# A change to a kernel

A Trainium2 kernel in raw Bass for eight cores. Each change is traced through the code before it is run; then its result is given, and at the end why.

## The inputs

From the reference program:

~~~python
D_MODEL = 2048
BATCH = 1
SEQ = 256
DEPTH = 1
MLA_HEADS = 8
MLA_NOPE = 128
MLA_ROPE = 64
MLA_QK = MLA_NOPE + MLA_ROPE
MLA_V = 128
MLA_Q_RANK = 768
MLA_KV_RANK = 512
MLA_WIDTH = MLA_HEADS * MLA_V
ROPE_THETA = 10000.0
Q_BLOCK = 128
MOBA_HEADS = 8
MOBA_HEAD_DIM = 128
MOBA_WIDTH = MOBA_HEADS * MOBA_HEAD_DIM
MOBA_BLOCK = 256
MOBA_TOPK = 3
MOBA_Q_CHUNK = 16
MIX_WIDTH = MLA_WIDTH + MOBA_WIDTH
IN_SPLITS = [MLA_Q_RANK, MLA_KV_RANK, MLA_ROPE, MOBA_WIDTH, MOBA_WIDTH, MOBA_WIDTH]
IN_COLS = sum(IN_SPLITS)
PEER_HEADS = 8
PEER_NKEYS = 128
PEER_EXPERTS = PEER_NKEYS * PEER_NKEYS
PEER_DKEY = 256
PEER_TOPK = 16
PEER_TOKEN_CHUNK = 128
EPS = 1e-6
NEG = -1e30
kernel_name = 'hymba_mla_moba_peer_layer'
_drawn_inputs = setup_inputs
def setup_inputs(seed: int = 0) -> dict:
    key = jax.random.key(seed)
    ks = jax.random.split(key, 22)
    L = DEPTH
    def nrm(k, shape, scale):
        return jax.random.normal(k, shape, jnp.float32) * scale
    def gain(k, shape):
        return 1.0 + 0.02 * jax.random.normal(k, shape, jnp.float32)
    return {
        'x': nrm(ks[0], (BATCH, SEQ, D_MODEL), 1.0),
        'c': nrm(ks[1], (BATCH, D_MODEL), 1.0),
        'w_ada': nrm(ks[2], (L, D_MODEL, 6 * D_MODEL), 0.5 * D_MODEL ** -0.5),
        'b_ada': nrm(ks[3], (L, 6 * D_MODEL), 0.01),
        'g_pre_mix': gain(ks[4], (L, D_MODEL)),
        'w_in': nrm(ks[5], (L, D_MODEL, IN_COLS), D_MODEL ** -0.5),
        'g_q_lat': gain(ks[6], (L, MLA_Q_RANK)),
        'w_uq': nrm(ks[7], (L, MLA_Q_RANK, MLA_HEADS * MLA_QK), MLA_Q_RANK ** -0.5),
        'g_kv_lat': gain(ks[8], (L, MLA_KV_RANK)),
        'w_ukv': nrm(ks[9], (L, MLA_KV_RANK, MLA_HEADS * (MLA_NOPE + MLA_V)), MLA_KV_RANK ** -0.5),
        'g_out_mla': gain(ks[10], (L, MLA_WIDTH)),
        'g_out_moba': gain(ks[11], (L, MOBA_WIDTH)),
        'w_out': nrm(ks[12], (L, MIX_WIDTH, D_MODEL), MIX_WIDTH ** -0.5),
        'g_post_mix': gain(ks[13], (L, D_MODEL)),
        'g_pre_ffn': gain(ks[14], (L, D_MODEL)),
        'w_peer_q': nrm(ks[15], (L, D_MODEL, PEER_HEADS * PEER_DKEY), D_MODEL ** -0.5),
        'sub_keys_1': nrm(ks[16], (L, PEER_HEADS, PEER_NKEYS, PEER_DKEY // 2), (PEER_DKEY // 2) ** -0.5),
        'sub_keys_2': nrm(ks[17], (L, PEER_HEADS, PEER_NKEYS, PEER_DKEY // 2), (PEER_DKEY // 2) ** -0.5),
        'u_experts': nrm(ks[18], (L, PEER_EXPERTS, D_MODEL), D_MODEL ** -0.5),
        'v_experts': nrm(ks[19], (L, PEER_EXPERTS, D_MODEL), (PEER_HEADS * PEER_TOPK) ** -0.5),
        'g_post_ffn': gain(ks[20], (L, D_MODEL)),
    }
def setup_inputs(seed=0):
    import zlib
    import numpy as np
    out = dict(_drawn_inputs(seed))
    spreads = {}
    factors = {'g_q_lat': 4.474, 'g_post_ffn': 8.0}
    for name, (base, spread) in spreads.items():
        noise = np.random.default_rng([zlib.crc32(name.encode()), seed]).standard_normal(out[name].shape)
        drawn = base * np.exp(spread * noise) if base else spread * noise
        out[name] = __import__('jax').numpy.asarray(drawn.astype(out[name].dtype))
    for name, factor in factors.items():
        out[name] = (out[name] * factor).astype(out[name].dtype)
    return out
~~~

## The kernel

This version passes the check below. Parts that the changes do not touch are left out, as marked.

~~~python
from contextlib import ExitStack
import numpy as np
import concourse.bass as bass
from concourse import mybir
CORES = 8
P = 128
D = 2048
T = 256
OWN = T // CORES
KD = D // P
QR, KVR, ROPE, HD, MH = 768, 512, 64, 128, 8
KQ, KKV = QR // P, KVR // P
HW = MH * HD
NK, PH, PK = 128, 8, 16
EXPERTS = NK * NK
HS = P // OWN
LISTS = 2 * PH // HS
HR = PH // HS
CB = 512
CC = CB // P
EPS = 1e-6
BIG = -1e30
WRING = 4
RING = 4
SLOT = 2 * D
ROWS = 8
QUARTERS = 4
QC = KD // QUARTERS
QW = 2 * QC * P
QT = KD // 4
WT = KD // 2
G_GATE1, G_SHIFT2, G_SCALE2 = QUARTERS, QUARTERS + 1, QUARTERS + 2
ADA_TILES = QUARTERS * QT + 3 * WT
ADA_AT = (28, 34, 36, 38)
G2_RING = 1
MULTI = 5
MULTI_AT = (0, 1, 8, 15, 22)
OUTSIDE = float(2 ** 20)
AHEAD = 2
# ... lines 40 to 42 left out
ACT = mybir.ActivationFunctionType
ALU = mybir.AluOpType
AX = mybir.AxisListType.X
C_ID, C_ROT, C_SUM, C_IOTA = 0, 128, 192, 320
C_SLOPE = 336
C_REL = C_SLOPE + 8
C_LOADED = C_REL + T
C_BIAS = (C_LOADED, C_LOADED + T, C_REL)
C_COS, C_SIN = C_LOADED + 2 * T, C_LOADED + 4 * T
C_PICK = C_SIN + 2 * T
R_GATE1, R_OM, R_SHIFT2, R_SCALE2, R_PF, R_GATE2, R_OF, R_ALL = range(8)
C_ALL = C_PICK + R_ALL * OWN
V_C, V_B, V_PM, V_Q, V_KV, V_ATT, V_ALL = 0, 16, 48, 64, 70, 74, 90
STREAM = (("p1", KD // 2, 2 * (KVR + ROPE + HW)), ("p2", KD, 2 * HW + QR), ("uq", KQ // 2, 2 * MH * (HD + ROPE)),
          ("uk", 1, MH * KVR), ("uv", 1, KKV * HW), ("out", KD // 2, SLOT), ("pq", KD // 2, SLOT),
          ("sub", 1, 2 * PH * NK), ("gate2", KD // 2 - G2_RING, SLOT))
FIRST, END, TILES = {}, {}, []
# ... lines 60 to 62 left out
    END[_name] = len(TILES)
HALVES = ((slice(0, P // 2), slice(P // 2, P)), (slice(P // 2, P), slice(0, P // 2)))
# ... lines 65 to 71 left out
def v_row(n):
    q = n % ROWS
    return 2 * ((END["gate2"] - WRING + q // 2) % WRING) + q % 2
def ada_group(n):
    if n < QUARTERS * QT:
        return n // QT, n % QT, KD // QT, QW
    g, i = divmod(n - QUARTERS * QT, WT)
    return QUARTERS + g, i, KD // WT, D
def ada_done(n):
    g, i, rows, _ = ada_group(n)
    return KD * g + rows * (i + 1)
def places(core):
    return (core * OWN + np.arange(T)) % T
def turns(core):
    half = ROPE // 2
    inv = (np.float32(10000.0) ** (-np.arange(half, dtype=np.float32) / np.float32(half))).astype(np.float32)
    ang = (places(core).astype(np.float32)[:, None] * inv[None, :]).astype(np.float32)
    return np.ascontiguousarray(np.stack([np.tile(f(ang).T.astype(np.float32), (2, 1)) for f in (np.cos, np.sin)], 1))
def tables(core):
# ... lines 91 to 96 left out
    t[:, C_SUM:C_SUM + P] = np.tile(np.eye(OWN, dtype=np.float32), (HS, HS))
# ... lines 98 to 103 left out
    t[:, C_REL:C_REL + T] = np.tile((places(core)[None, :] - q).astype(np.float32), (HS, 1))
    return t
def build(nc, args, out):
    base = -(-nc.sbuf_base // 64) * 64
    def at(name, off, shape, dt=F32):
        return nc.alloc_sbuf_tensor_at(name, shape, dt, offset=base + off)
# ... lines 110 to 127 left out
    stage = at("stage", z + 16384, [P, CB])
    t1 = at("t1", z, [P, CB])
    h2 = at("h2", z + 2048, [P, CB])
# ... lines 131 to 168 left out
    om = at("om", z + 13312, [P, CB])
    pf = at("pf", z + 15360, [P, CB])
    sc2 = at("sc2", z + 17408, [P, CB])
# ... lines 172 to 181 left out
    x1 = at("x1", z + 3456, [P, CB])
    oT = at("oT", z + 5504, [P, 2 * MH, OWN])
# ... lines 184 to 198 left out
    q_ss, o_ss, y_ss, n_ss, f_ss = (small[:, a:b] for a, b in ((80, 81), (82, 84), (84, 85), (85, 86), (86, 87)))
    q_r, o_r, y_r, n_r, f_r = (small[:, a:b] for a, b in ((88, 89), (90, 92), (92, 93), (93, 94), (94, 95)))
    S_Q, S_O, S_Y, S_N, S_F = 128, 130, 132, 133, 134
    rkv = rx[:, 0:T]
# ... lines 203 to 218 left out
    with ExitStack() as ctx:
        ps = ctx.enter_context(nc.psum_tensor("ps", [P, 8, 512], F32))
        def sem(name):
            return ctx.enter_context(nc.semaphore(name))
# ... lines 223 to 227 left out
        v_full = [sem(f"v_full{q}") for q in range(ROWS)]
        w_used, ada_used, ones_ok, c_exp, c_ok = map(sem, ("w_used", "ada_used", "ones_ok", "c_exp", "c_ok"))
        x_sq, x_mm, x_aff, x_root, xr_ok, h_ok = map(sem, ("x_sq", "x_mm", "x_aff", "x_root", "xr_ok", "h_ok"))
        mod_mm, mod_ok, gate1_ev, gate1_mm = map(sem, ("mod_mm", "mod_ok", "gate1_ev", "gate1_mm"))
        p1_ev, kv_sq, kv_mm, kv_aff, kv_root, kv_ok = map(sem, ("p1_ev", "kv_sq", "kv_mm", "kv_aff", "kv_root", "kv_ok"))
        q_sq, q_ev, q_mm, q_aff, q_root, q_ok, mv_ev = map(sem, ("q_sq", "q_ev", "q_mm", "q_aff", "q_root", "q_ok", "mv_ev"))
# ... lines 234 to 238 left out
        ol_mm, ol_ev, o_sq, o_mm, o_aff, o_root, o_nrm, ot_mm, o_ok, sel_ok, csb_ok = map(sem, (
            "ol_mm", "ol_ev", "o_sq", "o_mm", "o_aff", "o_root", "o_nrm", "ot_mm", "o_ok", "sel_ok", "csb_ok"))
        wide_mm, wide_ev = sem("wide_mm"), sem("wide_ev")
        y_sq, y_mm, y_aff, y_root, x1_ok = map(sem, ("y_sq", "y_mm", "y_aff", "y_root", "x1_ok"))
        n_sq, n_mm, n_aff, n_root = map(sem, ("n_sq", "n_mm", "n_aff", "n_root"))
        h2_ok, h2t_mm, h2t_ev, hb_part, hb_rest = map(sem, ("h2_ok", "h2t_mm", "h2t_ev", "hb_part", "hb_rest"))
        pq_ev, pqt_mm, pqt_ev, key_ev, r_peak, r_exp, idx_ok = map(sem, (
            "pq_ev", "pqt_mm", "pqt_ev", "key_ev", "r_peak", "r_exp", "idx_ok"))
# ... lines 247 to 257 left out
        def w_tile(m):
            return wring[:, m % WRING, :]
        turn = cst[0:ROPE, C_COS:C_COS + 4 * T].rearrange("p (f s t) -> p f s t", f=2, s=2)
        def flat(tile):
            return tile.rearrange("p a b -> p (a b)")
        def per_chunk(cols, n=KD, t=OWN):
            return cols.unsqueeze(2).to_broadcast([P, n, t])
        def per_token(row, n=KD, t=OWN):
            return row.unsqueeze(1).to_broadcast([P, n, t])
        def block_rows(j):
            return slice(j * OWN, (j + 1) * OWN)
        @block.sync
        def _(sp):
# ... lines 271 to 274 left out
            for m, (name, i, width) in enumerate(TILES):
                if m >= WRING:
                    sp.wait_ge(w_used, m - WRING + 1)
                i += G2_RING if name == "gate2" else 0
                sp.dma_start(w_tile(m)[:, 0:width], args[f"w_{name}"][i]).then_inc(w_full[m % WRING], 16)
# ... lines 280 to 285 left out
        def _(pool):
# ... lines 287 to 291 left out
            def gather(table, n, own, multi, row, full):
                kind, i = UNITS[n]
                index = own[:, i:i + 1] if kind == "own" else multi[:, i:i + 1]
                pool.indirect_dma_start(row, None, args[table], bass.IndirectOffsetOnAxis(ap=index, axis=0),
                                        bounds_check=EXPERTS - 1, oob_is_err=False).then_inc(full, 16)
            def gather_u(n):
                if n >= ROWS:
                    kind, i = UNITS[n - ROWS]
                    if kind == "own":
                        pool.wait_ge(u_dot, 2 * (i + 1))
                    else:
                        pool.wait_ge(tr_mm, CC * (i + 1))
                gather("u_experts", n, idx, idx_m, u_rows[:, n % ROWS, :], u_full[n % ROWS])
            def gather_v(n):
                if n >= ROWS:
                    pool.wait_ge(v_mm, n - ROWS + 1)
                elif n < ROWS - 2:
                    pool.wait_ge(w_used, END["gate2"] - WRING + n // 2 + 1)
                else:
                    pool.wait_ge(g2_mm, 1)
                gather("v_experts", n, idx_v, idx_mv, v_rows[:, v_row(n), :], v_full[n % ROWS])
# ... lines 313 to 326 left out
        def _(pe):
            mm = nc.tensor.matmul
            def w_wait(m):
                pe.wait_ge(w_full[m % WRING], 16 * (m // WRING + 1))
            def mod_sum(g):
                pe.wait_ge(ada_used, KD * (g + 1))
                for m in range(2 * QC):
                    c0 = 2 * QC * g + m
                    last = mm(ps[:, 7, c0:c0 + 1], acc[:, g % 2, m * P:(m + 1) * P], ones[:, 0:1], start=True, stop=True)
                last.then_inc(mod_mm, 1)
            pe.wait_ge(ones_ok, 1)
            pe.wait_ge(x_sq, 1)
# ... lines 339 to 343 left out
            for c in range(CC):
                last = nc.tensor.transpose(ps[:, 1, c * P:(c + 1) * P], stage[:, c * P:(c + 1) * P], ident)
            last.then_inc(own_mm, 1)
            pe.wait_ge(x_aff, 1)
            pe.wait_ge(own_ev, 1)
            for k in range(KD):
# ... lines 350 to 364 left out
                if k % 2:
                    last.then_inc(w_used, 1)
            for k in range(KD):
                m = FIRST["p2"] + k
# ... lines 369 to 377 left out
                for j in range(HS):
                    n = min(CB, HW + QR - j * CB)
                    last = mm(ps[block_rows(j), 4, 0:n], hT[:, k, 0:OWN], w_tile(m)[:, HW + j * CB:HW + j * CB + n],
                              start=k == 0, stop=k == KD - 1)
                last.then_inc(w_used, 1)
                if k == KD // 2:
                    pe.wait_ge(kv_sq, 1)
# ... lines 385 to 387 left out
                if k == KD // 2 + 2:
                    pe.wait_ge(p1_ev, 7)
                    pe.wait_ge(ada_used, KD * (G_GATE1 + 1))
                    for j in range(HS):
                        last = mm(ps[block_rows(j), 6, :], ones[:, 0:OWN], acc[:, G_GATE1 % 2, j * CB:(j + 1) * CB],
                                  start=True, stop=True)
                    last.then_inc(mod_mm, 1)
            def token_sum(col, n, parts, ready, done):
                pe.wait_ge(ready, 1)
                mm(ps[0:n, 7, col:col + parts.shape[1]], same[0:n, 0:n], parts[0:n], start=True, stop=True).then_inc(done, 1)
            def feature_major(bank, src, done, n=P):
                for c in range(CC):
                    last = nc.tensor.transpose(ps[:, bank, c * P:c * P + n], src[0:n, c * P:(c + 1) * P], ident[0:n, 0:n])
                last.then_inc(done, 1)
            token_sum(S_Q, 3 * OWN, q_ss, q_sq, q_mm)
            pe.wait_ge(q_ev, 1)
            pe.wait_ge(p1_ev, 7)
            for c in range(2):
                last = nc.tensor.transpose(ps[:, 5, c * P:(c + 1) * P], stage[:, c * P:(c + 1) * P], ident)
            last.then_inc(mq_mm, 1)
            pe.wait_ge(kv_ok, 1)
# ... lines 409 to 421 left out
            for c in (2, 3):
                last = nc.tensor.transpose(ps[:, 5, c * P:c * P + 3 * OWN], stage[0:3 * OWN, c * P:(c + 1) * P],
                                           ident[0:3 * OWN, 0:3 * OWN])
            last.then_inc(ql_mm, 1)
            pe.wait_ge(ql_ev, 1)
            for k in range(KQ):
# ... lines 428 to 434 left out
                if k % 2:
                    last.then_inc(w_used, 1)
            pe.wait_ge(uq_tm_ev, 1)
            r0 = 2 * OWN
# ... lines 439 to 449 left out
            for h in range(MH):
                g, j = h // HS, h % HS
                last = mm(ps[block_rows(j), g, :], qn[:, h % CC, h // CC, :], w_tile(m)[:, h * KVR:(h + 1) * KVR],
                          start=True, stop=True)
            last.then_inc(w_used, 1)
            def probs_t(g0):
                for b in range(2):
                    for g in (g0, g0 + 1):
                        last = nc.tensor.transpose(ps[:, 5 + b, g * P:(g + 1) * P], sc[:, g, b * P:(b + 1) * P], ident)
                last.then_inc(pt_mm, 1)
# ... lines 460 to 464 left out
                for g in range(2):
                    c0 = (b % 2) * T + g * P
                    last = nc.tensor.transpose(ps[:, 2 + b // 2, c0:c0 + P], qa_tm[:, g, b * P:(b + 1) * P], ident)
            last.then_inc(qt_mm, 1)
            pe.wait_ge(qa_ev, 2)
            pe.wait_ge(rope_ok, 1)
            for g in range(2):
                for b in range(KKV):
                    mm(ps[:, 4, g * T:(g + 1) * T], qa[:, b, g * P:(g + 1) * P], kvT[:, b, :], start=b == 0, stop=False)
                last = mm(ps[:, 4, g * T:(g + 1) * T], rp[:, g * P:(g + 1) * P], rp[:, T:2 * T], start=False, stop=True)
            last.then_inc(s_mm, 1)
            pe.wait_ge(pt_ev, 1)
            for g in range(2):
                for b in range(2):
                    for j in range(HS):
                        h = g * HS + j
                        mm(ps[block_rows(j), 2, (2 + g) * P:(3 + g) * P], probT[:, b, 2 * P + h * OWN:2 * P + (h + 1) * OWN],
                           mv[:, b, h * HD:(h + 1) * HD], start=b == 0, stop=b == 1)
            pe.wait_ge(s_prob, 2)
            probs_t(0)
            pe.wait_ge(pt_ev, 2)
            for b in range(KKV):
                for t in range(2):
                    last = mm(ps[:, b // 2, (b % 2) * T:(b % 2 + 1) * T], kvtok[:, t, b * P:(b + 1) * P], probT[:, t, 0:T],
                              start=t == 0, stop=t == 1)
            last.then_inc(ol_mm, 1)
            pe.wait_ge(ol_ev, 2)
            m = FIRST["uv"]
            w_wait(m)
            for g in range(2):
                for b in range(KKV):
                    for j in range(HS):
                        h = g * HS + j
                        last = mm(ps[block_rows(j), 2, g * P:(g + 1) * P], ola[:, b, h * OWN:(h + 1) * OWN],
                                  w_tile(m)[:, b * HW + h * HD:b * HW + (h + 1) * HD], start=b == 0, stop=b == KKV - 1)
            last.then_inc(w_used, 1)
            token_sum(S_O, P, o_ss, o_sq, o_mm)
            pe.wait_ge(o_nrm, 1)
            feature_major(3, stage, ot_mm)
            def own_product(name, bank, chunk):
                for k in range(KD):
                    m = FIRST[name] + k // 2
                    if k % 2 == 0:
                        w_wait(m)
                    for j in range(HS):
                        c0 = (k % 2) * D + j * CB
                        last = mm(ps[block_rows(j), bank, :], chunk(k), w_tile(m)[:, c0:c0 + CB],
                                  start=k == 0, stop=k == KD - 1)
                    if k % 2:
                        last.then_inc(w_used, 1)
            def repeated(bank, r, start=True, stop=True):
                for j in range(HS):
                    last = mm(ps[block_rows(j), bank, :], cst[0:R_ALL, C_PICK + r * OWN:C_PICK + (r + 1) * OWN],
                              wide[:, j * CB:(j + 1) * CB], start=start, stop=stop)
                return last
            def mod_wide(g, bank, r):
                pe.wait_ge(ada_used, KD * (g + 1))
                for j in range(HS):
                    mm(ps[block_rows(j), bank, :], ones[:, 0:OWN], acc[:, g % 2, j * CB:(j + 1) * CB], start=True, stop=False)
                repeated(bank, r, start=False).then_inc(mod_mm, 1)
            pe.wait_ge(ld_wide, 16)
            repeated(0, R_GATE1, stop=False)
            pe.wait_ge(gate1_ev, 1)
            for j in range(HS):
                last = mm(ps[block_rows(j), 0, :], ident[:, j * OWN:(j + 1) * OWN], gg2[:, :], start=False, stop=True)
            last.then_inc(gate1_mm, 1)
            pe.wait_ge(o_ok, 1)
            own_product("out", 4, lambda k: oT[:, k, :])
            for bank, r in ((5, R_OM), (6, R_PF), (3, R_OF)):
                repeated(bank, r).then_inc(wide_mm, 1)
            token_sum(S_Y, P, y_ss, y_sq, y_mm)
            mod_wide(G_SHIFT2, 1, R_SHIFT2)
            token_sum(S_N, P, n_ss, n_sq, n_mm)
            mod_wide(G_SCALE2, 2, R_SCALE2)
            pe.wait_ge(wide_ev, 3)
            pe.wait_ge(h2_ok, 1)
            feature_major(3, h2, h2t_mm)
            pe.wait_ge(h2t_ev, 1)
            own_product("pq", 4, lambda k: h2T[:, k % CC, k // CC, :])
            pe.wait_ge(pq_ev, 1)
            feature_major(5, stage, pqt_mm)
            pe.wait_ge(pqt_ev, 1)
            m = FIRST["sub"]
            w_wait(m)
            for c in range(CC):
                for j in range(HS):
                    n = j * LISTS + c
                    last = mm(ps[block_rows(j), 1, c * NK:(c + 1) * NK], pqT[:, c, j, :], w_tile(m)[:, n * NK:(n + 1) * NK],
                              start=True, stop=True)
            last.then_inc(w_used, 1)
            def gate2(lo, hi):
                for i in range(lo, hi):
                    n, m = ADA_TILES + i, FIRST["gate2"] + i - G2_RING
                    if i < G2_RING:
                        pe.wait_ge(ada_full[n % RING], 16 * (n // RING + 1))
                        w = ring[:, n % RING, :]
                    else:
                        w_wait(m)
                        w = w_tile(m)
                    for k in (2 * i, 2 * i + 1):
                        for j in range(HS):
                            c0 = (k % 2) * D + j * CB
                            last = mm(ps[block_rows(j), 7, :], csb[:, k, :], w[:, c0:c0 + CB], start=False, stop=k == KD - 1)
                    last.then_inc(gate_used if i < G2_RING else g2_mm if i == KD // 2 - 1 else w_used, 1)
            pe.wait_ge(csb_ok, 1)
            repeated(7, R_GATE2, stop=False)
            gate2(0, 4)
            pe.wait_ge(tabs_ok, 1)
            for t in range(OWN):
                g = t // 4
                pe.wait_ge(oh_ok, 2 * t + 2)
                if t % 4 == 0 and g >= 2:
                    pe.wait_ge(oht_ev, g - 1)
# ... lines 578 to 598 left out
            def broadcast(t):
                for hf in range(2):
                    if t >= 1:
                        pe.wait_ge(u_dot, 2 * (t - 1) + hf + 1)
                    for n in range(2):
                        c0 = hf * (D // 2) + n * CB
                        last = mm(ps[:, 1 + 2 * hf + n, :], sel[:, t, :], hbw[:, c0:c0 + CB], start=True, stop=True)
                    last.then_inc(bc_mm, 1)
# ... lines 607 to 620 left out
            def shared_sum(s):
                pe.wait_ge(pd_ev, s + 1)
                mm(ps[:, 7, P + s * OWN:P + (s + 1) * OWN], dot_p[:, :], same[:, 0:OWN], start=True, stop=True).then_inc(md_mm, 1)
# ... lines 624 to 628 left out
            def first_half(n):
                kind, i = UNITS[n]
                if kind == "own":
                    broadcast(i)
                else:
                    shared_dots(n, i)
                    shared_sum(i)
# ... lines 636 to 652 left out
        def _(act):
            fn = nc.scalar.activation
            chain = [0]
            def link(ins):
                chain[0] += 1
                ins.then_inc(act_chain, 1)
                act.wait_ge(act_chain, chain[0])
            act.wait_ge(ld_vec, 16)
            fn(cs, vec[:, V_C:V_C + KD], ACT.Exp, scale=-1.0).then_inc(c_exp, 1)
            act.wait_ge(ld_x, 16)
            fn(flat(sqx[:, :, :]), flat(hT[:, :, :]), ACT.Square).then_inc(x_sq, 1)
            fn(stage[:, :].rearrange("p (c j t) -> p c j t", c=CC, j=HS),
               hT[:, :, 0:OWN].rearrange("p (j c) t -> p c j t", c=CC), ACT.Copy).then_inc(own_in, 1)
            act.wait_ge(x_aff, 1)
            fn(rx[:, :], rx[:, :], ACT.Sqrt).then_inc(x_root, 1)
            act.wait_ge(own_mm, 1)
            fn(x1[:, :], ps[:, 1, :], ACT.Copy).then_inc(own_ev, 1)
            act.wait_ge(xr_ok, 1)
            for k in range(KD):
# ... lines 672 to 675 left out
                fn(hT[:, k, :], hT[:, k, :], ACT.Identity, bias=mod[:, c0:c0 + 1],
                   scale=sc1[:, k:k + 1]).then_inc(h_ok, 1)
            act.wait_ge(w_used, END["p1"])
            for b in range(2):
                fn(flat(kvT[:, 2 * b:2 * b + 2, :]), ps[:, b, :], ACT.Copy).then_inc(p1_ev, 1)
# ... lines 681 to 683 left out
            act.wait_ge(p1_ev, 2)
            fn(flat(kvsq[:, :, :]), flat(kvT[:, :, :]), ACT.Square).then_inc(kv_sq, 1)
            act.wait_ge(mod_mm, G_GATE1 + 1)
            fn(gg2[:, :], ps[:, 6, :], ACT.Copy).then_inc(gate1_ev, 1)
            act.wait_ge(kv_aff, 1)
            fn(rkv, rkv, ACT.Sqrt).then_inc(kv_root, 1)
            act.wait_ge(w_used, END["p2"])
            fn(stage[0:3 * OWN, 2 * P:CB], ps[0:3 * OWN, 4, 2 * P:CB], ACT.Square, accum_out=q_ss[0:3 * OWN]).then_inc(q_sq, 1)
            fn(stage[:, 0:2 * P], ps[:, 4, 0:2 * P], ACT.Copy).then_inc(q_ev, 1)
            act.wait_ge(q_aff, 1)
            fn(q_r[0:3 * OWN], q_r[0:3 * OWN], ACT.Sqrt).then_inc(q_root, 1)
            act.wait_ge(mq_mm, 1)
            fn(qT[:, 0:2, :, :].rearrange("p c j t -> p (c j t)"), ps[:, 5, 0:2 * P], ACT.Copy).then_inc(mq_ev, 1)
            for n in range(4):
                fn(mv[:, n // 2, (n % 2) * 512:(n % 2 + 1) * 512], ps[:, n, :], ACT.Copy).then_inc(mv_ev, 1)
            def exps(n, g0):
                act.wait_ge(s_peak, n)
                for g in (g0, g0 + 1):
                    last = fn(sc[:, g, :], sc[:, g, :], ACT.Exp, bias=npeak[:, g:g + 1], accum_out=esum[:, g:g + 1])
                last.then_inc(s_exp, 1)
            def probs_out(n, g0):
                act.wait_ge(pt_mm, n)
                fn(probT[:, :, g0 * P:(g0 + 2) * P], ps[:, 5:7, g0 * P:(g0 + 2) * P], ACT.Copy).then_inc(pt_ev, 1)
            act.wait_ge(kt_mm, 1)
            for t in range(2):
                fn(kvtok[:, t, :], ps[:, 2 + t, :], ACT.Copy).then_inc(kt_ev, 1)
            exps(1, 2)
            act.wait_ge(w_used, END["uq"])
            fn(uq_tm[:, :], ps[0:3 * OWN, 4, :], ACT.Copy).then_inc(uq_tm_ev, 1)
            act.wait_ge(ut_mm, 1)
            fn(rp[:, 0:T], ps[0:ROPE, 5, T:2 * T], ACT.Copy).then_inc(uq_ev, 1)
            fn(qn[:, :, :, :].rearrange("p c j t -> p (c j t)"), ps[:, 5, 0:T], ACT.Copy).then_inc(uq_ev, 1)
            act.wait_ge(w_used, END["uk"])
            for g in range(2):
                fn(qa_tm[:, g, :], ps[:, g, :], ACT.Copy).then_inc(qa_tm_ev, 1)
            probs_out(1, 2)
            act.wait_ge(qt_mm, 1)
            for b in range(2):
                fn(flat(qa[:, 2 * b:2 * b + 2, :]), ps[:, 2 + b, :], ACT.Copy).then_inc(qa_ev, 1)
            exps(2, 0)
            probs_out(2, 0)
            act.wait_ge(ol_mm, 1)
            for b in range(2):
                fn(flat(ola[:, 2 * b:2 * b + 2, :]), ps[:, b, :], ACT.Copy).then_inc(ol_ev, 1)
            act.wait_ge(w_used, END["uv"])
            act.dma_start(wide[:, :], args["wide"]).then_inc(ld_wide, 16)
            for g in range(2):
                last = fn(stage[:, g * T:(g + 1) * T], ps[:, 2, g * T:(g + 1) * T], ACT.Square, accum_out=o_ss[:, g:g + 1])
            last.then_inc(o_sq, 1)
            act.wait_ge(o_aff, 1)
            fn(o_r, o_r, ACT.Sqrt).then_inc(o_root, 1)
            act.wait_ge(w_used, END["out"])
            fn(stage[:, :], ps[:, 4, :], ACT.Square, accum_out=y_ss).then_inc(y_sq, 1)
            for n, (dst, bank) in enumerate(((om, 5), (pf, 6), (gg2, 3))):
                act.wait_ge(wide_mm, n + 1)
                fn(dst[:, :], ps[:, bank, :], ACT.Copy).then_inc(wide_ev, 1)
            act.wait_ge(y_aff, 1)
            fn(y_r, y_r, ACT.Sqrt).then_inc(y_root, 1)
            act.wait_ge(x1_ok, 1)
            fn(stage[:, :], x1[:, :], ACT.Square, accum_out=n_ss).then_inc(n_sq, 1)
            act.wait_ge(n_aff, 1)
            fn(n_r, n_r, ACT.Sqrt).then_inc(n_root, 1)
            act.wait_ge(h2t_mm, 1)
            fn(h2T[:, :, :, :].rearrange("p c j t -> p (c j t)"), ps[:, 3, :], ACT.Copy).then_inc(h2t_ev, 1)
            fn(hb[:, 0, :], h2[:, :], ACT.Copy).then_inc(hb_part, 1)
            for part in (1, 2):
                act.wait_ge(hb_rest, part)
                fn(hb[:, part, :], rest[:, :], ACT.Copy).then_inc(hb_part, 1)
            act.wait_ge(hb_part, 3)
            for part in range(3):
                for j in range(HS):
                    act.dma_start(hbw[block_rows(part), j * CB:(j + 1) * CB], hb[block_rows(j), part, :]).then_inc(hb_ld, 16)
            act.wait_ge(w_used, END["pq"])
            fn(stage[:, :], ps[:, 4, :], ACT.Copy).then_inc(pq_ev, 1)
            act.wait_ge(pqt_mm, 1)
            fn(pqT[:, :, :, :].rearrange("p c j t -> p (c j t)"), ps[:, 5, :], ACT.Copy).then_inc(pqt_ev, 1)
            act.wait_ge(w_used, END["sub"])
            fn(rwork[:, 0:512], ps[:, 1, :], ACT.Copy).then_inc(key_ev, 1)
            act.wait_ge(r_peak, 1)
            fn(gates, gates, ACT.Exp).then_inc(r_exp, 1)
            for g in range(OWN // 4):
                act.wait_ge(oht_mm, g + 1)
                fn(flat(oh1T[:, 4 * g:4 * g + 4, :]), ps[:, 2 + g % 2, :], ACT.Copy).then_inc(oht_ev, 1)
            act.wait_ge(gate_ok, 1)
            act.wait_ge(zero_ok, 1)
            for kind, i in UNITS:
                if kind == "own":
                    act.wait_ge(u_dot, 2 * i + 2)
                    link(fn(gelu[:, i:i + 1], dots[:, i, 0:1], ACT.Gelu, bias=dots[:, i, 1:2]))
                    for to, of in HALVES:
                        last = fn(mixw[to, i, i:i + 1], gelu[of, i:i + 1], ACT.Copy, scale=gate1[of, i:i + 1])
                    last.then_inc(mix_ok, 1)
                    continue
                for c in range(CC):
                    act.wait_ge(tr_mm, CC * i + c + 1)
                    fn(flat(uT[:, CC * c:CC * (c + 1), :]), ps[:, 5 + c % 2, :], ACT.Copy).then_inc(tr_ev, 1)
# ... lines 780 to 785 left out
            act.wait_ge(v_mm, len(UNITS))
            fn(stage[:, :], ps[:, 0, :], ACT.Square, accum_out=f_ss).then_inc(f_sq, 1)
            act.wait_ge(f_aff, 1)
            fn(f_r, f_r, ACT.Sqrt).then_inc(f_root, 1)
        @block.vector
        def _(dve):
            tt, ts, stt = nc.vector.tensor_tensor, nc.vector.tensor_scalar, nc.vector.scalar_tensor_tensor
            copy, rsum_of, recip = nc.vector.tensor_copy, nc.vector.reduce_sum, nc.vector.reciprocal
            chain = [0]
            def link(ins):
                chain[0] += 1
                ins.then_inc(dve_chain, 1)
                dve.wait_ge(dve_chain, chain[0])
            def mean_eps(dst, src, n):
                return ts(dst, src, 1.0 / n, EPS, ALU.mult, ALU.add)
            def ada(lo, hi):
                for n in range(lo, hi):
                    g, i, per_tile, cols = ada_group(n)
                    dve.wait_ge(ada_full[n % RING], 16 * (n // RING + 1))
                    if i == 0 and g >= 2:
                        dve.wait_ge(mod_mm, g - 1)
                    for kk in range(per_tile):
                        k = per_tile * i + kk
                        src, a = ring[:, n % RING, kk * cols:(kk + 1) * cols], acc[:, g % 2, 0:cols]
                        if k == 0:
                            ins = ts(a, src, cs[:, 0:1], None, ALU.mult)
                        else:
                            dve.wait_ge(ada_used, KD * g + k)
                            ins = stt(a, src, cs[:, k:k + 1], a, ALU.mult, ALU.add)
                        ins.then_inc(ada_used, 1)
            def mod_out(g):
                dve.wait_ge(mod_mm, g + 1)
                a, b = 2 * QC * g, 2 * QC * (g + 1)
                link(tt(mod[:, a:b], ps[:, 7, a:b], vec[:, V_B + a:V_B + b], ALU.add))
                stt(sc1[:, g * QC:(g + 1) * QC], mod[:, a + QC:b], 1.0, vec[:, V_PM + g * QC:V_PM + (g + 1) * QC],
                    ALU.add, ALU.mult).then_inc(mod_ok, 1)
            def rms_inverse(r, col, n, summed, affine, root):
                rows_, cols = r.shape
                dve.wait_ge(summed, 1)
                mean_eps(r, ps[0:rows_, 7, col:col + cols], n).then_inc(affine, 1)
                dve.wait_ge(root, 1)
                link(recip(r, r))
            nc.vector.memset(ones[:, :], 1.0).then_inc(ones_ok, 1)
            dve.wait_ge(c_exp, 1)
            link(ts(cs, cs, 1.0, None, ALU.add))
            link(recip(cs, cs))
            tt(cs, cs, vec[:, V_C:V_C + KD], ALU.mult).then_inc(c_ok, 1)
# ... lines 833 to 848 left out
            link(ts(mask, rel, 0.0, BIG, ALU.is_gt, ALU.mult))
            link(stt(near, rel, cst[:, C_SLOPE:C_SLOPE + 1], mask, ALU.mult, ALU.add))
            stt(rel, rel, cst[:, C_SLOPE + 1:C_SLOPE + 2], mask, ALU.mult, ALU.add)
            copy(cst[0:R_ALL, C_PICK:C_PICK + R_ALL * OWN].rearrange("p (r t) -> p r t", r=R_ALL),
                 cst[0:R_ALL, C_ID:C_ID + R_ALL].unsqueeze(2).to_broadcast([R_ALL, R_ALL, OWN]))
# ... lines 854 to 862 left out
            for b in range(KKV):
                ins = stt(kvT[:, b, :], kvT[:, b, :], vec[:, V_KV + b:V_KV + b + 1], rkv, ALU.mult, ALU.mult)
            ins.then_inc(kv_ok, 1)
            ada(ADA_AT[0], ADA_AT[1])
            def biased(n, bank, g0, table, scale):
                dve.wait_ge(s_mm, n)
                for g in range(2):
                    c0 = C_BIAS[table[g]]
                    ins = stt(sc[:, g0 + g, :], ps[:, bank, g * T:(g + 1) * T], scale, cst[:, c0:c0 + T], ALU.mult, ALU.add)
                link(ins)
                link(nc.vector.reduce_max(peak[:, g0:g0 + 2], sc[:, g0:g0 + 2, :], AX))
                ts(npeak[:, g0:g0 + 2], peak[:, g0:g0 + 2], -1.0, None, ALU.mult).then_inc(s_peak, 1)
            def probs(n, g0):
                dve.wait_ge(s_exp, n)
                link(recip(erec[:, g0:g0 + 2], esum[:, g0:g0 + 2]))
                for g in (g0, g0 + 1):
                    ins = ts(sc[:, g, :], sc[:, g, :], erec[:, g:g + 1], None, ALU.mult)
                ins.then_inc(s_prob, 1)
            rms_inverse(q_r[0:3 * OWN], S_Q, QR, q_mm, q_aff, q_root)
            ts(stage[0:3 * OWN, 2 * P:CB], ps[0:3 * OWN, 4, 2 * P:CB], q_r[0:3 * OWN], None, ALU.mult).then_inc(q_ok, 1)
            biased(1, 6, 2, (1, 2), HD ** -0.5)
            dve.wait_ge(ql_mm, 1)
            for c in range(2):
                ins = tt(qT[:, 2 + c, 0:3, :], ps[:, 5, (2 + c) * P:(2 + c) * P + 3 * OWN].rearrange("p (j t) -> p j t", j=3),
                         per_chunk(vec[:, V_Q + 3 * c:V_Q + 3 * c + 3], 3), ALU.mult)
            ins.then_inc(ql_ev, 1)
            probs(1, 2)
            ada(ADA_AT[1], ADA_AT[2])
            dve.wait_ge(rot_mm, 1)
            turned = flat(sc[0:ROPE, 0:2, :])
            tt(turned, ps[0:ROPE, 4, :], sin, ALU.mult)
            link(tt(rp[:, :], rp[:, :], cos, ALU.mult))
            tt(rp[:, :], rp[:, :], turned, ALU.add).then_inc(rope_ok, 1)
            biased(2, 4, 0, (0, 0), (HD + ROPE) ** -0.5)
            probs(2, 0)
            ada(ADA_AT[2], ADA_AT[3])
            rms_inverse(o_r, S_O, HW, o_mm, o_aff, o_root)
            for g in range(2):
                ins = ts(stage[:, g * T:(g + 1) * T], ps[:, 2, g * T:(g + 1) * T], o_r[:, g:g + 1], None, ALU.mult)
            ins.then_inc(o_nrm, 1)
            dve.wait_ge(ot_mm, 1)
            tt(oT[:, :, :], ps[:, 3, :].rearrange("p (k t) -> p k t", k=KD), per_chunk(vec[:, V_ATT:V_ATT + KD]), ALU.mult
               ).then_inc(o_ok, 1)
            copy(sel[:, :, :], same[0:3 * OWN, 0:OWN].unsqueeze(2).to_broadcast([3 * OWN, OWN, P])).then_inc(sel_ok, 1)
            copy(csb[:, :, :], per_chunk(cs)).then_inc(csb_ok, 1)
            copy(ident_b[:, :], ident)
            link(nc.vector.tensor_tensor_scan(count_b[:, :], ones[:, :], ones[:, :], -1.0, ALU.mult, ALU.add))
            ts(down_b[:, :], count_b[:, :], -1.0, float(NK), ALU.mult, ALU.add).then_inc(tabs_ok, 1)
            nc.vector.memset(mixw[:, :, :], 0.0).then_inc(zero_ok, 1)
            ada(ADA_AT[3], ADA_TILES)
            dve.wait_ge(gate1_mm, 1)
            dve.wait_ge(wide_ev, 1)
            link(tt(om[:, :], ps[:, 0, :], om[:, :], ALU.mult))
            tt(t1[:, :], ps[:, 4, :], om[:, :], ALU.mult)
            rms_inverse(y_r, S_Y, D, y_mm, y_aff, y_root)
            dve.wait_ge(own_ev, 1)
            stt(x1[:, :], t1[:, :], y_r, x1[:, :], ALU.mult, ALU.add).then_inc(x1_ok, 1)
            rms_inverse(n_r, S_N, D, n_mm, n_aff, n_root)
            dve.wait_ge(mod_mm, 1 + G_SCALE2)
            dve.wait_ge(wide_ev, 2)
            link(stt(sc2[:, :], ps[:, 2, :], 1.0, pf[:, :], ALU.add, ALU.mult))
            link(stt(h2[:, :], x1[:, :], n_r, sc2[:, :], ALU.mult, ALU.mult))
            tt(h2[:, :], h2[:, :], ps[:, 1, :], ALU.add).then_inc(h2_ok, 1)
            dve.wait_ge(hb_part, 1)
            tt(rest[:, :], h2[:, :], hb[:, 0, :], ALU.subtract).then_inc(hb_rest, 1)
            dve.wait_ge(hb_part, 2)
            tt(rest[:, :], rest[:, :], hb[:, 1, :], ALU.subtract).then_inc(hb_rest, 1)
            def top16(n, vals, out_v, out_i):
                for h in range(n):
                    ins = nc.vector.max(out_v[:, h, 0:8], vals(h))
                link(ins)
                for h in range(n):
                    ins = nc.vector.max_index(out_i[:, h, 0:8], out_v[:, h, 0:8], vals(h))
                link(ins)
                for h in range(n):
                    ins = nc.vector.match_replace(vals(h), out_v[:, h, 0:8], vals(h), -3.4e38)
                link(ins)
                for h in range(n):
                    ins = nc.vector.max(out_v[:, h, 8:16], vals(h))
                link(ins)
                for h in range(n):
                    ins = nc.vector.max_index(out_i[:, h, 8:16], out_v[:, h, 8:16], vals(h))
                link(ins)
            dve.wait_ge(key_ev, 1)
            top16(LISTS, lambda n: keys[:, n, :], top_v, top_i)
            copy(top_f, top_i)
            cand4 = cand.rearrange("p (h a b) -> p h a b", h=HR, a=PK)
            full = [P, HR, PK, PK]
            tv = top_v.rearrange("p (h s) k -> p h s k", s=2)
            tf = top_f.rearrange("p (h s) k -> p h s k", s=2)
            link(tt(cand4, tv[:, :, 0, :].unsqueeze(3).to_broadcast(full),
                    tv[:, :, 1, :].unsqueeze(2).to_broadcast(full), ALU.add))
            top16(HR, lambda h: cand[:, h * PK * PK:(h + 1) * PK * PK], pick_v, pick_s)
            tt(gates, pick_v, pick_v[:, :, 0:1].to_broadcast([P, HR, PK]), ALU.subtract).then_inc(r_peak, 1)
            ts(slot_u[:, 0], pick_s, 4, None, ALU.logical_shift_right)
            link(ts(slot_u[:, 1], pick_s, PK - 1, None, ALU.bitwise_and))
            link(copy(slot_f, slot_u))
            for s in range(2):
                link(tt(cand4, slot_f[:, s].unsqueeze(3).to_broadcast(full),
                        iota.unsqueeze(1).unsqueeze(1).to_broadcast(full), ALU.is_equal))
                link(tt(cand4, cand4, tf[:, :, s, :].unsqueeze(2).to_broadcast(full), ALU.mult))
                link(rsum_of(half_id[:, s], cand4, AX))
            half_1, half_2 = (half_id[:, n].rearrange("p h k -> p (h k)") for n in range(2))
            link(tt(row_id, half_1, half_2, ALU.add))
            link(ts(wrap, row_id, float(NK), -float(NK), ALU.is_ge, ALU.mult))
            link(tt(row_id, row_id, wrap, ALU.add))
            nc.vector.transpose(colT[:, :], half_2)
            link(nc.vector.transpose(rowT[:, :], row_id))
            dve.wait_ge(tabs_ok, 1)
            for t in range(OWN):
                ts(oh1[:, t, :], count_b[:, :], rowT[:, t:t + 1], None, ALU.is_equal).then_inc(oh_ok, 1)
                ts(oh2[:, t, :], count_b[:, :], colT[:, t:t + 1], None, ALU.is_equal).then_inc(oh_ok, 1)
            link(stt(expert, half_1, float(NK), half_2, ALU.mult, ALU.add))
            nc.vector.transpose(idx_f[:, :], expert)
            dve.wait_ge(r_exp, 1)
# ... lines 978 to 981 left out
            dve.wait_ge(cnt_mm, 1)
            link(ts(multi[:, :], ps[:, 1, 0:NK], 2.0, None, ALU.is_ge))
            link(nc.vector.tensor_tensor_scan(rank[:, :], ones[:, :], multi[:, :], 0.0, ALU.mult, ALU.add))
            link(stt(multi[:, :], rank[:, :], float(MULTI), multi[:, :], ALU.is_le, ALU.mult))
            tt(slots[:, :], multi[:, :], rank[:, :], ALU.mult).then_inc(slots_ok, 1)
            link(tt(multi[:, :], multi[:, :], down_b[:, :], ALU.mult))
            link(nc.vector.max(best[:, :], multi[:, :]))
            ahead, col, more = (dec[:, n, :] for n in range(3))
            ts(col, best[:, :], -1.0, float(NK), ALU.mult, ALU.add)
            ts(more, best[:, :], 0.0, OUTSIDE, ALU.is_equal, ALU.mult)
            link(ts(ahead, best[:, :], cst[:, C_SLOPE + 2:C_SLOPE + 3], None, ALU.add))
            link(stt(col, ahead, float(NK), col, ALU.mult, ALU.add))
            link(ts(ahead, ahead, 0.0, float(EXPERTS), ALU.is_lt, ALU.mult))
            link(tt(more, more, ahead, ALU.add))
            tt(idx_m[:, :], col, more, ALU.add)
            for to, of in HALVES:
                ins = tt(idx_mv[to, :], dec[of, 1, :], dec[of, 2, :], ALU.add)
            ins.then_inc(idxm_ok, 1)
            link(copy(gate_p[:, 0, :], gateT[:, :]))
# ... lines 1001 to 1004 left out
            for g in range(OWN // 4):
                dve.wait_ge(look_mm, g + 1)
                for t in range(4 * g, 4 * g + 4):
                    ins = stt(oh2[:, t, :], ps[:, 4 + g % 3, (t % 4) * NK:(t % 4 + 1) * NK], 1.0, oh2[:, t, :],
                              ALU.mult, ALU.mult, accum_out=slot[:, t:t + 1])
                ins.then_inc(look_used, 1)
            dve.wait_ge(look_used, OWN // 4)
            link(ts(off[:, :], slot[:, :], 0.0, OUTSIDE, ALU.is_gt, ALU.mult))
            tt(idx[:, :], idx_f[:, :], off[:, :], ALU.add)
            for to, of in HALVES:
                ins = tt(idx_v[to, :], idx_f[of, :], off[of, :], ALU.add)
            ins.then_inc(idx_ok, 1)
            link(tt(equal, slot[:, :].unsqueeze(2).to_broadcast([P, OWN, MULTI]),
# ... lines 1018 to 1021 left out
            ins.then_inc(gw_ok, 1)
            link(ts(off[:, :], slot[:, :], 0.0, None, ALU.is_equal))
            tt(gate1[:, :], gateT[:, :], off[:, :], ALU.mult).then_inc(gate_ok, 1)
            dve.wait_ge(gam_mm, 1)
# ... lines 1026 to 1029 left out
            dve.wait_ge(g2_mm, 1)
            dve.wait_ge(wide_ev, 3)
            tt(gg2[:, :], ps[:, 7, :], gg2[:, :], ALU.mult).then_inc(g2_ok, 1)
            dve.wait_ge(gam_ok, 1)
            for n, (kind, i) in enumerate(UNITS):
# ... lines 1035 to 1041 left out
                for hf in range(2):
                    dve.wait_ge(bc_mm, 2 * i + hf + 1)
                    half = u_rows[:, n % ROWS, hf * (D // 2):(hf + 1) * (D // 2)]
                    stt(half, half, 1.0, flat(ps[:, 1 + 2 * hf:3 + 2 * hf, :]), ALU.mult, ALU.mult,
                        accum_out=dots[:, i, hf:hf + 1]).then_inc(u_dot, 1)
            dve.wait_ge(g2_ok, 1)
            nc.vector.memset(f_r, 1.0).then_inc(f_pre, 1)
# ... lines 1049 to 1051 left out
            for b in range(2):
                half = slice(b * (CB // 2), (b + 1) * (CB // 2))
                stt(res[:, half], gg2[:, half], f_r, x1[:, half], ALU.mult, ALU.add).then_inc(f_out, 1)
def row_tiles(w, per_tile):
    n = w.shape[1]
    return np.ascontiguousarray(w.reshape(-1, per_tile, P, n).transpose(0, 2, 1, 3).reshape(-1, P, per_tile * n))
def columns(v):
    return np.asarray(v).reshape(-1, P).T
def feature_major(x):
    return x.T.reshape(KD, P, -1).transpose(1, 0, 2)
def kernel(**inputs):
# ... lines 1063 to 1079 left out
    queries = np.concatenate([c for j in range(HS) for c in (
        mq_h[:, 0, j], mq_h[:, 1, j], *((q_k[:, 0, j], q_k[:, 1, j]) if j < 3 else ()))], 1)
    wide = {R_GATE1: bias[4], R_OM: a["g_post_mix"][0], R_SHIFT2: bias[5], R_SCALE2: bias[6], R_PF: a["g_pre_ffn"][0],
            R_GATE2: bias[7], R_OF: a["g_post_ffn"][0]}
    shared = {
        "vec": np.ascontiguousarray(np.concatenate([columns(v) for v in (
# ... lines 1086 to 1102 left out
    for core in range(CORES):
# ... lines 1104 to 1106 left out
    args = {n: nc.dram_tensor(n, v.shape, F32, kind="ExternalInput").ap() for n, v in maps[0].items()}
    out = nc.dram_tensor("out", (P, CB), F32, kind="ExternalOutput").ap()
# ... lines 1109 to 1113 left out
~~~

## The check

Each version is built for the chip and then run in the instruction-level simulator with its race detector on. The run must end, and the outputs must be finite and agree with the reference within bounds. A version can fail by a data race, a semaphore race, a deadlock, NaN or inf, wrong values, a read of memory that it has not written, or a refusal by the build. The simulator fills memory that was never written with NaN and refuses most reads of bytes that still belong to an earlier tile. The race detector takes semaphore waits and drains, with what follows from them, as order. Queue order serves between TensorE's matmuls and transposes, except in the row-tile case below; on another engine it does not order a compute instruction's write after an earlier compute instruction's read, whatever the distance. It also counts as data races, when nothing orders them, two engines on one PSUM bank and 32-partition quadrant, reads included; two matmuls from different row tiles of one tiling mode into one bank and quadrant; and two Pool instructions in which different Q7 cores both read or both write the same 16 partitions, the cores being counted from each operand's start partition. A wait on an engine's compute instruction covers its earlier compute instructions. Most reads of SBUF or PSUM bytes last written under another tensor's name are refused, padding included.

## Change 1, to the kernel above

~~~diff
--- before.py
+++ after.py
@@ -501,7 +501,7 @@
             token_sum(S_O, P, o_ss, o_sq, o_mm)
             pe.wait_ge(o_nrm, 1)
             feature_major(3, stage, ot_mm)
-            def own_product(name, bank, chunk):
+            def own_product(name, bank, chunk, between=lambda k: None):
                 for k in range(KD):
                     m = FIRST[name] + k // 2
                     if k % 2 == 0:
@@ -512,6 +512,7 @@
                                   start=k == 0, stop=k == KD - 1)
                     if k % 2:
                         last.then_inc(w_used, 1)
+                    between(k)
             def repeated(bank, r, start=True, stop=True):
                 for j in range(HS):
                     last = mm(ps[block_rows(j), bank, :], cst[0:R_ALL, C_PICK + r * OWN:C_PICK + (r + 1) * OWN],
@@ -529,13 +530,17 @@
                 last = mm(ps[block_rows(j), 0, :], ident[:, j * OWN:(j + 1) * OWN], gg2[:, :], start=False, stop=True)
             last.then_inc(gate1_mm, 1)
             pe.wait_ge(o_ok, 1)
-            own_product("out", 4, lambda k: oT[:, k, :])
-            for bank, r in ((5, R_OM), (6, R_PF), (3, R_OF)):
-                repeated(bank, r).then_inc(wide_mm, 1)
+            def for_the_norms(k):
+                if k == 5:
+                    for bank, r in ((5, R_OM), (6, R_PF), (3, R_OF)):
+                        repeated(bank, r).then_inc(wide_mm, 1)
+                if k == 9:
+                    mod_wide(G_SHIFT2, 1, R_SHIFT2)
+                if k == 13:
+                    mod_wide(G_SCALE2, 2, R_SCALE2)
+            own_product("out", 4, lambda k: oT[:, k, :], for_the_norms)
             token_sum(S_Y, P, y_ss, y_sq, y_mm)
-            mod_wide(G_SHIFT2, 1, R_SHIFT2)
             token_sum(S_N, P, n_ss, n_sq, n_mm)
-            mod_wide(G_SCALE2, 2, R_SCALE2)
             pe.wait_ge(wide_ev, 3)
             pe.wait_ge(h2_ok, 1)
             feature_major(3, h2, h2t_mm)
@@ -732,11 +737,11 @@
             last.then_inc(o_sq, 1)
             act.wait_ge(o_aff, 1)
             fn(o_r, o_r, ACT.Sqrt).then_inc(o_root, 1)
-            act.wait_ge(w_used, END["out"])
-            fn(stage[:, :], ps[:, 4, :], ACT.Square, accum_out=y_ss).then_inc(y_sq, 1)
             for n, (dst, bank) in enumerate(((om, 5), (pf, 6), (gg2, 3))):
                 act.wait_ge(wide_mm, n + 1)
                 fn(dst[:, :], ps[:, bank, :], ACT.Copy).then_inc(wide_ev, 1)
+            act.wait_ge(w_used, END["out"])
+            fn(stage[:, :], ps[:, 4, :], ACT.Square, accum_out=y_ss).then_inc(y_sq, 1)
             act.wait_ge(y_aff, 1)
             fn(y_r, y_r, ACT.Sqrt).then_inc(y_root, 1)
             act.wait_ge(x1_ok, 1)
@@ -912,17 +917,20 @@
             ada(ADA_AT[3], ADA_TILES)
             dve.wait_ge(gate1_mm, 1)
             dve.wait_ge(wide_ev, 1)
-            link(tt(om[:, :], ps[:, 0, :], om[:, :], ALU.mult))
+            tt(om[:, :], ps[:, 0, :], om[:, :], ALU.mult)
+            dve.wait_ge(mod_mm, 1 + G_SCALE2)
+            dve.wait_ge(wide_ev, 2)
+            link(stt(sc2[:, :], ps[:, 2, :], 1.0, pf[:, :], ALU.add, ALU.mult))
+            dve.wait_ge(y_sq, 1)
             tt(t1[:, :], ps[:, 4, :], om[:, :], ALU.mult)
             rms_inverse(y_r, S_Y, D, y_mm, y_aff, y_root)
             dve.wait_ge(own_ev, 1)
-            stt(x1[:, :], t1[:, :], y_r, x1[:, :], ALU.mult, ALU.add).then_inc(x1_ok, 1)
+            ins = stt(x1[:, :], t1[:, :], y_r, x1[:, :], ALU.mult, ALU.add)
+            ins.then_inc(x1_ok, 1)
+            dve.wait_ge(x1_ok, 1)
+            tt(sc2[:, :], x1[:, :], sc2[:, :], ALU.mult)
             rms_inverse(n_r, S_N, D, n_mm, n_aff, n_root)
-            dve.wait_ge(mod_mm, 1 + G_SCALE2)
-            dve.wait_ge(wide_ev, 2)
-            link(stt(sc2[:, :], ps[:, 2, :], 1.0, pf[:, :], ALU.add, ALU.mult))
-            link(stt(h2[:, :], x1[:, :], n_r, sc2[:, :], ALU.mult, ALU.mult))
-            tt(h2[:, :], h2[:, :], ps[:, 1, :], ALU.add).then_inc(h2_ok, 1)
+            stt(h2[:, :], sc2[:, :], n_r, ps[:, 1, :], ALU.mult, ALU.add).then_inc(h2_ok, 1)
             dve.wait_ge(hb_part, 1)
             tt(rest[:, :], h2[:, :], hb[:, 0, :], ALU.subtract).then_inc(hb_rest, 1)
             dve.wait_ge(hb_part, 2)
~~~

### Trace

1. The hunks in order.
 - `own_product` gains `between`, called after each `k`.
 - Three `repeated` calls (banks 5, 6, 3; `wide_mm`) and two `mod_wide` calls (banks 1, 2; `mod_mm`) move into the "out" product at k = 5, 9, 13.
 - ACT copies `om`, `pf`, `gg2` (`wide_ev`) before its `y_sq` square rather than after it.
 - DVE drops the link after `om`, forms `sc2` early, adds waits on `y_sq` and `x1_ok`, multiplies `x1` into `sc2`, and makes `h2` with one `stt` reading bank 1.

2. PE loop by hand. At k = 0 `w_wait(FIRST["out"])` runs and four matmuls start bank 4. At k = 5, `last.then_inc(w_used, 1)` fires for the third tile, then `between(5)` issues 12 matmuls. k = 9 and 13 are also odd, so each release precedes its insert. k = 15 has the last release and `between` does nothing. `w_used` still rises by 8, so `END["out"]` still means that bank 4 is complete. The inner `last` in `repeated` is local to that function.

3. Does an inserted `start=True` spoil the open sum in bank 4? The Trainium skill's PSUM page confines the clear to the written bank and quadrants. The inserts write banks 5, 6, 3, 1 and 2, never 4. Inside `mod_wide`, the `ones` matmul with `start=True, stop=False` still comes right before `repeated(bank, r, start=False)`, and the bank holds only that group. No row-tile pair is newly formed in any bank.

4. Are those banks free at k = 5, 9, 13?
 - Banks 5 and 6: ACT's last read is `probs_out(2, 0)`; PE passed `pe.wait_ge(pt_ev, 2)`.
 - Bank 1: ACT's copy to `ola`; PE passed `ol_ev` 2.
 - Bank 2: ACT's square gives `o_sq`, taken in `token_sum(S_O...)`; DVE's scaling gives `o_nrm`, also taken.
 - Bank 3: DVE's `oT` product gives `o_ok`, taken before `own_product`.
 Every reader is waited for before the first insert.

5. Can PE stall for ever at k = 13? `mod_wide(G_SCALE2...)` needs `ada_used` >= 16*7 = 112. `ADA_TILES` is 4*4 + 3*8 = 40 and the last call is `ada(38, 40)`, tiles 6 and 7 of group 6, rows 12 to 15, ending at 112. Before it, DVE waits `ot_mm`, which PE gave before the product, then only does copies and a memset. `ada` itself waits `ada_full` and, at n = 32, `mod_mm` 5, given during p2. The issue of the ring loads is left out; the printed sync weight loop holds no ring load. At k = 9 the need is 96, which tile 31 reaches within `ada(28, 34)`.

6. Next waits after `ada`: `gate1_mm` (before the product), `wide_ev` 1 (ACT, after k = 5), `mod_mm` 7 (k = 13), `wide_ev` 2. ACT reaches its copies after `o_root`, whose inputs come from PE's S_O sum before the product. Neither the PE inserts nor these copies need anything produced after `y_sq`. `token_sum(S_N)` needs `n_sq`, thus `x1_ok`, thus `mod_mm` 7; that increment now precedes it in PE's queue. The order moved on both sides, and the chain has no cycle.

7. Semaphore values: `wide_mm` reaches 1, 2, 3 in the order om, pf, OF; ACT reads 5, 6, 3 in that order. `mod_mm` is 5 after gate1, 6 after shift2, 7 after scale2. All increments remain on PE in the same sequence. `y_sq` and `x1_ok` are set once each and now have one more waiter, which clears nothing.

8. Bank 4 between ACT and DVE. Formerly `wide_ev` 1 followed the square on ACT and so covered it; that cover is gone. Does `tt(t1, ps[:, 4, :], om)` now collide with the square? `dve.wait_ge(y_sq, 1)` stands immediately ahead, and `y_sq` follows ACT's `w_used` wait. Thus both PE's writes and ACT's read are finished.

9. The dropped link after `om`. `t1` reads `om` written two DVE instructions earlier. The `sc2` `stt` is linked, and that chain wait covers the earlier `om` write. The raw `sc2` needs `pf` (`wide_ev` 2) and bank 2 (`mod_mm` 7), both waited. Ordered.

10. `x1` uses `t1` and `y_r`; the link on `recip` in `rms_inverse` covers `t1`. `dve.wait_ge(x1_ok, 1)` precedes `tt(sc2, x1, sc2)`. ACT reads `x1` for its square at the same time, read against read. The product in `sc2` is covered by the link on the second `recip`, so `h2` sees it and `n_r`. The value is `x1*(1+scale)*pf*n_r + shift`, the same function up to rounding order.

11. Legality of `stt(h2, sc2, n_r, ps[:, 1, :])`: one PSUM input, one SBUF tensor, one SBUF pointer, all starting at partition 0. Bank 1 was completed before `mod_mm` 7, and is written next for "sub", after `h2_ok`. `tt(om, ps0, om)` is untouched in form.

12. Earlier writes into SBUF. `gg2` is overwritten by ACT after `wide_mm` 3, while PE reads it for gate1; those matmuls precede the increment on PE, so the wait covers them. `stage` for `y_sq` was read by PE's `feature_major(3, stage, ot_mm)`, ahead of `END["out"]`.

13. Aliasing: `om`, `pf`, `sc2` are now written while `oT` is still read, and `sc2` lives across both `stage` squares and `t1`. Nominally `pf` is `z + 15360` for 2048 bytes and `stage` is `z + 16384`. With one `z` these would overlap, but the passing order already wrote `stage` in `n_sq` while `pf` waited for `sc2`, so those two `z` values differ. Likewise `x1` at `z + 3456` and `h2` at `z + 2048` are live together, so `z` is reassigned in unprinted lines. With the same `z` as `oT` (5504 to 7552), `om`, `pf` and `sc2` (13312 to 19456) are clear of it. Whether `sc2` touches `stage` or `t1` rests on left-out lines; no printed line shows an overlap.

14. Bank 7: S_Y is written after `y_sq`; DVE's affine reads it after `y_mm`; S_N is written only after `n_sq`, which follows `x1_ok` and so that read. Removing `mod_wide` between the two sums takes away only `ada_used` waits, which now occur earlier. Bank 3's reuse for `h2` keeps `pe.wait_ge(wide_ev, 3)` and `h2_ok`.

15. Weighing: no fault follows from the printed lines. The riskiest new access is DVE's bank 4 read into `t1`, once covered by `wide_ev`, now closed by `dve.wait_ge(y_sq, 1)`. The residual risk is the unprinted placement of `sc2` against `stage`, `t1` or `oT`. The forecast is a pass.

Verdict before the run: it passes the check (chance of passing: 85 in 100).

### Result

The version passed the check.

## Why change 1 passed

A near version failed with a data race:

~~~text
PsumBankConflict: PSUM bank conflict (core 0): Activation READ(ps) and the earlier DVE READ(ps) both use PSUM bank 4, partitions 0-31, and nothing orders them: the earlier instruction is DVE instruction #175 and engine Activation is only synchronized with DVE instructions through #172.
Prior Instruction I-3105 : DVE TensorTensor wait:S[w_used]>=37 out=[dt.float32@t1_67_set:[[512, 128], [1, 512]]] in=[dt.float32@ps_set+2048:[[4096, 128], [1, 512]], dt.float32@om_106_set:[[512, 128], [1, 512]]] op=AluOpType.mult 
[cut]
~~~

From that version to this one:

~~~diff
--- before.py
+++ after.py
@@ -922,5 +922,5 @@
             dve.wait_ge(wide_ev, 2)
             link(stt(sc2[:, :], ps[:, 2, :], 1.0, pf[:, :], ALU.add, ALU.mult))
-            dve.wait_ge(w_used, END["out"])
+            dve.wait_ge(y_sq, 1)
             tt(t1[:, :], ps[:, 4, :], om[:, :], ALU.mult)
             rms_inverse(y_r, S_Y, D, y_mm, y_aff, y_root)
~~~

The weakest place is PSUM bank 4 between ScalarE and VectorE. In the kernel before the change, ACT issued the `y_sq` square of `ps[:, 4, :]` ahead of the `om`, `pf` and `gg2` copies. DVE's `wide_ev` wait therefore also covered that square, because a wait on an engine's compute instruction covers its earlier compute instructions. Moving the copies ahead of the square removes that cover. `dve.wait_ge(y_sq, 1)`, immediately before `tt(t1[:, :], ps[:, 4, :], om[:, :], ALU.mult)`, restores the order.

The near version had `dve.wait_ge(w_used, END["out"])` there, which is the printed `S[w_used]>=37` (8+16+3+1+1+8). It orders DVE after TensorE only. ACT's square waits for the same count, so neither read is ordered after the other. The message names exactly this: an Activation READ and a DVE READ of bank 4, partitions 0-31, unordered.

The deciding rule is that two engines on one bank and quadrant must be ordered, reads included. The check and the message state it, and the Trainium skill's PSUM page reports read-against-read collisions with wrong data on trn2.

The early inserts add no cycle: `mod_mm` 7 and `wide_ev` 2 depend on nothing produced after `y_sq`. The unlinked `om` write is covered by the link on the following `sc2` instruction.

The trace in hindsight. The forecast was right. Step 8 decided it: it saw that `wide_ev` no longer covers ACT's square and closed the gap with the `y_sq` wait. One detail in step 5 is false: DVE after `ot_mm` "only does copies and a memset". It also does the `oT` product, a `tensor_tensor_scan` and `ts(down_b...)`; none of these adds a wait on later PE work, so its conclusion stands. Step 5 left the ring loads unseen, and step 13 left the placement of `sc2` against `stage`, `t1` and `oT` unseen; the pass settles both for the simulator. The counts 40, 112, 96 and 12 hold.

To carry over. When instructions on one engine are reordered, list every wait elsewhere that covered a moved instruction only through a later increment. For two engines that read one PSUM bank and quadrant, wait on the other reader's own semaphore or on that of a later compute instruction of its engine; a wait on the matmul that filled the bank does not order them.
